# One hybrid layer: differential attention, recurrent and convolution branches, merge, feed-forward

A Trainium2 kernel in Tile, and a series of changes to it. Each change is traced through the code, then its result is given.

The kernel normalises and transposes 1024 tokens into `hT`, keeping most fp32 matmul operands as a rounded part and a remainder, and `mm3` forms three TensorE products per operand pair. Attention runs four heads of eight query blocks, and inside the block loop it runs the steps queued in `fills`: the next head's projections, the embedding product and the start of a convolution branch. The four branches are then gated and merged by `gates`, followed by the output projection, the feed-forward blocks and a final embedding gate. Working tiles come from tagged pools (38 slots of `u`, 6 of `t`, 8 of `t2`, two each of `raw`, `whi` and `wlo`), and PSUM tiles are drained by ScalarE or VectorE. The framework derives the semaphores from tile accesses; a slot is taken at a tile's first write and given back after its last access.

## The inputs

The reference program's inputs, by name, type and shape:

~~~text
x: float32 [1, 1024, 1024]
p: float32 [1, 1, 1024, 256]
rel_bias: float32 [32, 4]
g_pre_mix: float32 [1, 1024]
w_in: float32 [1, 1024, 9216]
att_lambda: float32 [1, 4, 64]
att_subnorm_g: float32 [1, 128]
lru_conv_w: float32 [1, 4, 512]
lru_conv_b: float32 [1, 512]
lru_wa: float32 [1, 8, 64, 64]
lru_ba: float32 [1, 8, 64]
lru_wx: float32 [1, 8, 64, 64]
lru_bx: float32 [1, 8, 64]
lru_lambda: float32 [1, 512]
sc_conv_w: float32 [1, 3, 512]
cf_conv_w: float32 [1, 31, 512]
cf_conv_b: float32 [1, 512]
cf_ln_g: float32 [1, 512]
cf_ln_b: float32 [1, 512]
gate_b: float32 [1, 4, 1024]
w_branch: float32 [1, 4, 512, 1024]
w_o: float32 [1, 1024, 1024]
g_post_mix: float32 [1, 1024]
g_pre_ffn: float32 [1, 1024]
w_ffn_in: float32 [1, 1024, 5632]
w_ffn_out: float32 [1, 2816, 1024]
g_post_ffn: float32 [1, 1024]
w_ple_in: float32 [1, 256, 1024]
g_ple: float32 [1, 1024]
w_ple_gate: float32 [1, 1024, 1024]
~~~

## The kernel

This version passes the check below.

~~~python
import math
from contextlib import ExitStack
import numpy as np
import concourse.bass as bass
import concourse.tile as tile
from concourse import mybir
from concourse.masks import make_identity
from concourse._compat import with_exitstack
F32 = mybir.dt.float32
F32R = mybir.dt.float32r
AF = mybir.ActivationFunctionType
ALU = mybir.AluOpType
AX = mybir.AxisListType.X
P = 128
S = 1024
D = 1024
NK = D // P
NT = S // P
HF = 512
HEADS = 4
BW = 512
NB = BW // P
HID = 2816
CF_K = 31
LAG = 2
NF = HID // P
EPS = 1e-6
LAM_INIT = 0.8 - 0.6 * math.exp(0.0)
C_Q, C_K, C_V, C_LX, C_LG, C_SB, C_SC, C_SX, C_CA, C_CG, C_GATE = [512 * i for i in range(11)]
MASKED = -8e30
U_BUFS, T_BUFS, T2_BUFS, RAW_BUFS, W_BUFS = 38, 6, 8, 2, 2
@with_exitstack
def tile_hybrid_layer(ctx: ExitStack, tc: tile.TileContext, a):
    nc = tc.nc
    x = a["x"][0]
    w_in = a["w_in"][0]
    w_br = a["w_branch"][0]
    cpool = ctx.enter_context(tc.tile_pool(name="cpool", bufs=1))
    up = ctx.enter_context(tc.tile_pool(name="up", bufs=U_BUFS))
    tp = ctx.enter_context(tc.tile_pool(name="tp", bufs=T_BUFS))
    t2 = ctx.enter_context(tc.tile_pool(name="t2", bufs=T2_BUFS))
    wp = ctx.enter_context(tc.tile_pool(name="wp", bufs=W_BUFS))
    gp = ctx.enter_context(tc.tile_pool(name="gp", bufs=2))
    sp = ctx.enter_context(tc.tile_pool(name="sp", bufs=4))
    dram = ctx.enter_context(tc.tile_pool(name="dram", bufs=1, space=bass.MemoryType.DRAM))
    serial = [0]
    def nm(s):
        serial[0] += 1
        return f"{s}_{serial[0]}"
    def utile(shape, dt, s):
        return up.tile(shape, dt, tag="u", name=nm(s))
    def ttile(n, s):
        return tp.tile([P, n], F32, tag="t", name=nm(s))
    def t2tile(s, dt=F32, shape=None):
        return t2.tile(shape or [P, HF], dt, tag="t2", name=nm(s))
    def stile(n, s):
        return sp.tile([P, n], F32, tag=f"s{n}", name=nm(s))
    def split(dst_hi, dst_lo, src, eng=None):
        nc.scalar.activation(dst_hi, src, AF.Copy)
        (eng or nc.vector).tensor_sub(dst_lo, src, dst_hi.bitcast(F32))
    ident = cpool.tile([P, P], F32, name="ident")
    make_identity(nc, ident)
    misc = cpool.tile([P, 16], F32, name="misc")
    eps_t, warm, sub_g, neglam, sp8, nsp8 = [misc[:, i:j] for i, j in ((0, 1), (1, 2), (2, 3), (3, 4), (4, 8), (8, 12))]
    nc.vector.memset(eps_t, EPS)
    nc.scalar.activation(warm, eps_t, AF.Sqrt)
    def bcast(ap, n, s, eng=None):
        g = utile([P, n], F32, s)
        (eng or nc.scalar).dma_start(g, ap.broadcast_to([P, n]))
        return g
    def rms_scale(ss, n):
        r = stile(1, "rms")
        nc.scalar.activation(r, ss, AF.Sqrt, scale=1.0 / n, bias=eps_t)
        o = stile(1, "rstd")
        nc.vector.reciprocal(o, r)
        return o
    def sumsq(src, junk):
        ss = stile(1, "ss")
        nc.scalar.activation(junk, src, AF.Square, accum_out=ss)
        return ss
    class HalfT:
        def __init__(self, s):
            self.hi = [[utile([P, 2, HF], F32R, s + "h") for _ in range(4)] for _ in range(2)]
            self.lo = [[utile([P, 2, HF], F32R, s + "l") for _ in range(4)] for _ in range(2)]
        def part(self, tab, k, c0, n):
            h = c0 // HF
            return tab[h][k // 2][:, k % 2, c0 - h * HF:c0 - h * HF + n]
        def his(self, k, c0, n):
            return self.part(self.hi, k, c0, n)
        def los(self, k, c0, n):
            return self.part(self.lo, k, c0, n)
    def transpose_in(pool, tag, src, dst, t):
        h, c0 = t // 4, (t % 4) * P
        for b in range(2):
            ps = pool.tile([P, HF], F32, tag=tag, name=nm("tr"))
            for j in range(4):
                k = 4 * b + j
                nc.tensor.transpose(ps[:, j * P:(j + 1) * P], src[:, k * P:(k + 1) * P], ident)
            v = ps.rearrange("p (g j c) -> p g j c", g=2, j=2)
            for g in range(2):
                hi = dst.hi[h][2 * b + g][:, :, c0:c0 + P]
                lo = dst.lo[h][2 * b + g][:, :, c0:c0 + P]
                split(hi, lo, v[:, g])
    def load_w(src, nk=NK, eng=None):
        raw = wp.tile([P, NK, P], F32, tag="raw", name=nm("raw"), bufs=RAW_BUFS)
        nc.sync.dma_start(raw[:, :nk, :], src.rearrange("(k p) c -> p k c", p=P))
        hi = wp.tile([P, NK, P], F32R, tag="whi", name=nm("whi"))
        lo = wp.tile([P, NK, P], F32R, tag="wlo", name=nm("wlo"))
        split(hi[:, :nk, :], lo[:, :nk, :], raw[:, :nk, :], eng)
        return hi, lo
    def load_row_w(src, shape, eng=None):
        raw = wp.tile(shape, F32, tag="raw", name=nm("raw"), bufs=RAW_BUFS)
        nc.sync.dma_start(raw, src)
        hi = wp.tile(shape, F32R, tag="whi", name=nm("whi"))
        lo = wp.tile(shape, F32R, tag="wlo", name=nm("wlo"))
        split(hi, lo, raw, eng)
        return hi, lo
    def load_row(src, shape, eng=None):
        raw = wp.tile(shape, F32, tag="raw", name=nm("raw"), bufs=RAW_BUFS)
        nc.sync.dma_start(raw, src)
        hi = utile(shape, F32R, "rwh")
        lo = utile(shape, F32R, "rwl")
        split(hi, lo, raw, eng)
        return hi, lo
    def mm3(ps, triples, start=True, stop=True):
        n = len(triples)
        for i, (lh, ll, rh, rl) in enumerate(triples):
            nc.tensor.matmul(ps, lhsT=lh, rhs=rh, start=start and i == 0, stop=False)
            nc.tensor.matmul(ps, lhsT=lh, rhs=rl, start=False, stop=False)
            nc.tensor.matmul(ps, lhsT=ll, rhs=rh, start=False, stop=stop and i == n - 1)
    def run(steps):
        for f in steps:
            f()
    mm_pools = [ctx.enter_context(tc.tile_pool(name="pmmA", bufs=2, space=bass.MemoryType.PSUM))]
    mm_next = [0]
    def mmtile(s):
        mm_next[0] += 1
        return mm_pools[mm_next[0] // 2 % len(mm_pools)].tile([P, HF], F32, tag="mm", name=nm(s))
    psA = ExitStack()
    pta = psA.enter_context(tc.tile_pool(name="ptaA", bufs=2, space=bass.MemoryType.PSUM))
    psc = psA.enter_context(tc.tile_pool(name="pscA", bufs=2, space=bass.MemoryType.PSUM))
    ed = dram.tile([S, D], F32, name="ed")
    def embed():
        w, pT = [], {}
        def turn(h):
            if not w:
                w.extend(load_row_w(a["w_ple_in"][0][k * P:(k + 1) * P, :], [P, D], nc.gpsimd) for k in range(2))
            hi, lo = utile([P, 2, HF], F32R, "pTh"), utile([P, 2, HF], F32R, "pTl")
            for t in range(2):
                pt = t2tile("pt").rearrange("p (u c) -> p u c", u=2)
                r0 = h * HF + t * 256
                nc.sync.dma_start(pt, a["p"][0, 0, r0:r0 + 256, :].rearrange("(u p) c -> p u c", p=P))
                ps = mmtile("trp")
                for k in range(2):
                    for u in range(2):
                        nc.tensor.transpose(ps[:, (2 * k + u) * P:(2 * k + u + 1) * P], pt[:, u, k * P:(k + 1) * P], ident)
                split(hi[:, :, t * 256:(t + 1) * 256], lo[:, :, t * 256:(t + 1) * 256],
                      ps.rearrange("p (k c) -> p k c", k=2))
            pT[h] = hi, lo
        def group(t, c):
            hi, lo = pT[t // 4]
            ts, cs = slice((t % 4) * P, (t % 4 + 1) * P), slice(c * HF, (c + 1) * HF)
            pe = mmtile("pe")
            mm3(pe, [(hi[:, k, ts], lo[:, k, ts], w[k][0][:, cs], w[k][1][:, cs]) for k in range(2)])
            e = t2tile("e")
            nc.scalar.activation(e, pe, AF.Copy)
            nc.scalar.dma_start(ed[t * P:(t + 1) * P, cs], e)
        steps = []
        for h in range(2):
            steps.append(lambda h=h: turn(h))
            steps += [lambda t=t, c=c: group(t, c) for t in range(4 * h, 4 * h + 4) for c in range(2)]
        return steps
    v_hl = {}
    def load_v(b, load, eng=None):
        c = C_V + b * 256
        return [load(w_in[q * 512:(q + 1) * 512, c:c + 256].rearrange("(k p) c -> p k c", p=P), [P, 4, 256], eng)
                for q in range(2)]
    def proj_v(b, t, wv):
        if t % 2 == 0:
            v_hl[b, t // 2] = utile([P, 2, 2, 2, P], F32R, "vhl")
        ps = mmtile("pv")
        mm3(ps[:, 0:256], [(hT.his(k, t * P, P), hT.los(k, t * P, P), wv[k // 4][0][:, k % 4, :],
                            wv[k // 4][1][:, k % 4, :]) for k in range(NK)])
        v = v_hl[b, t // 2][:, t % 2]
        split(v[:, :, 0, :], v[:, :, 1, :], ps[:, 0:256].rearrange("p (h c) -> p h c", c=P))
    def proj(col, evac, eng=None):
        w = []
        ps = {}
        def step(h, part):
            if not w:
                w.extend(load_w(w_in[:, col:col + P], eng=eng))
            hi, lo = w
            if part == 0:
                ps[h] = mmtile("pz")
            ks = range(part * 4, part * 4 + 4)
            mm3(ps[h], [(hi[:, k, :], lo[:, k, :], hT.his(k, h * HF, HF), hT.los(k, h * HF, HF)) for k in ks],
                part == 0, part == 1)
            if part == 1:
                evac(h, ps[h])
        return [lambda h=h, part=part: step(h, part) for h in range(2) for part in range(2)]
    def proj_qk(h, eng=None):
        qs, kh, kl = [None] * 2, [None] * 2, [None]
        own = (slice(0, 64), slice(64, P))
        def evac_q(half, ps):
            s = slice(half * HF, (half + 1) * HF)
            for m in range(2):
                if half == 0:
                    qs[m] = utile([P, S], F32R, "qs")
                r, o = own[m], own[1 - m]
                nc.scalar.activation(qs[m][r, s], ps[r], AF.Copy)
                nc.vector.tensor_sub(qs[m][o, s], ps[r], qs[m][r, s].bitcast(F32))
        def evac_k(half, ps):
            s = slice(half * HF, (half + 1) * HF)
            for m in range(2):
                if half == 0:
                    kh[m] = utile([P, S], F32R, "kh")
                    if m == 1:
                        kl[0] = utile([P, S], F32R, "kl")
            for m in range(2):
                r, o = own[m], own[1 - m]
                nc.scalar.activation(kh[m][r, s], ps[r], AF.Copy)
                nc.scalar.activation(kh[m][o, s], ps[r], AF.Copy)
                nc.vector.tensor_sub(kl[0][r, s], ps[r], kh[m][r, s].bitcast(F32))
        return (qs, kh, kl), proj(C_Q + h * P, evac_q, eng) + proj(C_K + h * P, evac_k, eng)
    def head(h, qk):
        q_st, k_hi, k_lo = qk
        state = {}
        s1a = cpool.tile([P, NT], F32, name=f"s1a_{h}")
        ssa = cpool.tile([P, NT], F32, name=f"ssa_{h}")
        def scores(i):
            W = (i + 1) * P
            near = min(W, 256)
            qs = slice(i * P, (i + 1) * P)
            def score(ps, m, c0, c1):
                r = slice(m * 64, (m + 1) * 64)
                nc.tensor.matmul(ps, lhsT=q_st[m][:, qs], rhs=k_hi[m][:, c0:c1], start=True, stop=False)
                nc.tensor.matmul(ps, lhsT=q_st[m][r, qs], rhs=k_lo[0][r, c0:c1], start=False, stop=True)
            b8 = bias8[:, h, 256 - near:256]
            ss = stile(1, "sums")
            pm = []
            def soft(row, mx, m):
                p = ttile(S, "prob")
                nc.scalar.activation(p[:, :W], row, AF.Exp, bias=mx, scale=0.125,
                                     accum_out=s1a[:, i:i + 1] if m == 0 else ss)
                pm.append(p)
            if W <= HF:
                sc = psc.tile([P, 2, HF], F32, tag="sc", name=nm("sc"))
                for m in range(2):
                    score(sc[:, m, :W], m, 0, W)
                nv = sc[:, :, W - near:W]
                nc.vector.tensor_add(nv, nv, b8[:, None, :].broadcast_to([P, 2, near]))
                mx = stile(2, "mx")
                nc.vector.tensor_reduce(mx, sc[:, :, :W], axis=AX, op=ALU.max)
                nc.vector.tensor_scalar(mx, mx, -0.125, None, op0=ALU.mult)
                for m in range(2):
                    soft(sc[:, m, :W], mx[:, m:m + 1], m)
            else:
                for m in range(2):
                    sc = psc.tile([P, 2, HF], F32, tag="sc", name=nm("sc"))
                    score(sc[:, 0, S - W:HF], m, 0, W - HF)
                    score(sc[:, 1, :], m, W - HF, W)
                    row = sc.rearrange("p b c -> p (b c)")[:, S - W:S]
                    nc.vector.tensor_add(row[:, W - near:W], row[:, W - near:W], b8)
                    mx = stile(1, "mx")
                    nc.vector.tensor_reduce(mx, row, axis=AX, op=ALU.max)
                    nc.vector.tensor_scalar(mx, mx, -0.125, None, op0=ALU.mult)
                    soft(row, mx, m)
            rs = stile(1, "rs")
            nc.vector.reciprocal(rs, ss)
            ratio = stile(1, "ratio")
            nc.vector.tensor_scalar(ratio, rs, s1a[:, i:i + 1], neglam, op0=ALU.mult, op1=ALU.mult)
            nc.vector.scalar_tensor_tensor(pm[0][:, :W], in0=pm[1][:, :W], scalar=ratio, in1=pm[0][:, :W],
                                           op0=ALU.mult, op1=ALU.add)
            return pm[0]
        def turn(i, p):
            out = []
            for g0 in range(0, i + 1, 4):
                n = min(4, i + 1 - g0)
                ps = pta.tile([P, HF], F32, tag="ta", name=nm("ptr"))
                for j in range(n):
                    nc.tensor.transpose(ps[:, j * P:(j + 1) * P], p[:, (g0 + j) * P:(g0 + j + 1) * P], ident)
                th = t2tile("pth", F32R)
                tl = t2tile("ptl", F32R)
                split(th[:, :n * P], tl[:, :n * P], ps[:, :n * P])
                out += [(th[:, j * P:(j + 1) * P], tl[:, j * P:(j + 1) * P]) for j in range(n)]
            return out
        def weigh(i, pt):
            av = pta.tile([P, HF], F32, tag="ta", name=nm("av"))
            for kb, (ph, pl) in enumerate(pt):
                v = v_hl[h // 2, kb // 2][:, kb % 2, h % 2]
                nc.tensor.matmul(av[:, 0:256], lhsT=ph, rhs=v, start=kb == 0, stop=False)
                nc.tensor.matmul(av[:, 0:256], lhsT=pl, rhs=v, start=False, stop=kb == i)
            if i == 0:
                state["o"] = utile([P, NT, P], F32, "oall")
            o = state["o"][:, i, :]
            nc.scalar.activation(o, av[:, 0:P], AF.Copy)
            nc.vector.tensor_add(o, o, av[:, P:256])
            junk = t2tile("junk")
            nc.scalar.activation(junk[:, 0:P], o, AF.Square, accum_out=ssa[:, i:i + 1])
        def finish():
            oall = state["o"]
            r1 = stile(8, "r1")
            nc.vector.reciprocal(r1, s1a)
            f = stile(8, "f")
            nc.vector.tensor_mul(f, ssa, r1)
            nc.vector.tensor_mul(f, f, r1)
            nc.scalar.activation(f, f, AF.Sqrt, scale=1.0 / P, bias=eps_t)
            f2 = stile(8, "f2")
            nc.vector.reciprocal(f2, f)
            nc.vector.tensor_mul(f2, f2, r1)
            nc.vector.tensor_mul(oall, oall, f2[:, :, None].broadcast_to([P, NT, P]))
            y = utile([P, S], F32, "ya")
            for b in range(2):
                ps = pta.tile([P, HF], F32, tag="ta", name=nm("otr"))
                for j in range(4):
                    nc.tensor.transpose(ps[:, j * P:(j + 1) * P], oall[:, 4 * b + j, :], ident)
                nc.scalar.activation(y[:, b * HF:(b + 1) * HF], ps, AF.Copy, scale=sub_g)
            return y
        return scores, turn, weigh, finish
    def attention(qk, fills):
        heads, y, ended = {}, [], 0
        def scores(n):
            h, i = divmod(n, NT)
            if i == 0:
                heads[h] = head(h, qk[h])
            return heads[h][0](i)
        prob = {0: scores(0)}
        for n in range(HEADS * NT):
            h, i = divmod(n, NT)
            done, todo = fills[h]
            if n + 1 < HEADS * NT:
                prob[n + 1] = scores(n + 1)
            pt = heads[h][1](i, prob.pop(n))
            if i < done:
                run(todo[len(todo) * i // done:len(todo) * (i + 1) // done])
            heads[h][2](i, pt)
            if i == 1 and h > 0:
                y.append(heads[h - 1][3]())
        y.append(heads[HEADS - 1][3]())
        return y
    merged = [None] * NK
    mT = []
    def gates(b, y, first=False, last=False, between=None):
        if last:
            mT.append(HalfT("mT"))
        for d in range(NK):
            gh, gl = load_w(w_in[:, C_GATE + b * D + d * P:C_GATE + b * D + (d + 1) * P])
            bh, bl = load_w(w_br[b][:, d * P:(d + 1) * P], NB)
            if first:
                merged[d] = utile([P, S], F32, "mrg")
            gs = []
            for h in range(2):
                pg = mmtile("pg")
                mm3(pg, [(gh[:, k, :], gl[:, k, :], hT.his(k, h * HF, HF), hT.los(k, h * HF, HF)) for k in range(NK)])
                g = gp.tile([P, HF], F32, tag="g", name=nm("gate"))
                nc.scalar.activation(g, pg, AF.Sigmoid, bias=gvec[:, b * NK + d:b * NK + d + 1])
                gs.append(g)
            for h in range(2):
                s = slice(h * HF, (h + 1) * HF)
                g = gs[h]
                pb = mmtile("pb")
                mm3(pb, [(bh[:, k, :], bl[:, k, :], y[k][0][:, s], y[k][1][:, s]) for k in range(NB)])
                if first:
                    nc.vector.tensor_mul(merged[d][:, s], pb, g)
                else:
                    nc.vector.tensor_mul(g, pb, g)
                    nc.vector.tensor_add(merged[d][:, s], merged[d][:, s], g)
                if last:
                    split(mT[0].his(d, h * HF, HF), mT[0].los(d, h * HF, HF), merged[d][:, s])
                if between is not None:
                    between(2 * d + h)
    def conv(c, src, name, bias, j, K, t0, n, ops=None):
        def tap(k):
            sh = K - 1 - k
            a0 = max(t0, sh)
            if a0 >= t0 + n:
                return
            o = c[:, a0 - t0:n]
            nc.vector.scalar_tensor_tensor(o, in0=src[:, a0 - sh:t0 + n - sh], scalar=cv(name, j, k), in1=o,
                                           op0=ALU.mult, op1=ALU.add)
        def first():
            if bias is None:
                nc.vector.tensor_scalar(c, src[:, t0:t0 + n], cv(name, j, K - 1), None, op0=ALU.mult)
            else:
                nc.vector.tensor_scalar(c, src[:, t0:t0 + n], cv(name, j, K - 1), cv(bias, j),
                                        op0=ALU.mult, op1=ALU.add)
        return [first] + [lambda k=k: tap(k) for k in range(K - 1)]
    cf_u = []
    def cf_proj():
        def tile_steps(j):
            sg = []
            def evac_g(h, ps):
                if h == 0:
                    cf_u.append(utile([P, S], F32, "cfu"))
                g = t2tile("cfg")
                nc.scalar.activation(g, ps, AF.Sigmoid)
                sg.append(g)
            def evac_a(h, ps):
                nc.vector.tensor_mul(cf_u[j][:, h * HF:(h + 1) * HF], ps, sg[h])
            return proj(C_CG + j * P, evac_g, nc.gpsimd) + proj(C_CA + j * P, evac_a, nc.gpsimd)
        return sum([tile_steps(j) for j in range(NB)], [])
    def cf_norm(c):
        y, rstd = [], []
        for h in range(2):
            s = slice(h * HF, (h + 1) * HF)
            sm = t2tile("sum")
            nc.vector.tensor_add(sm, c[0][:, s], c[1][:, s])
            for j in range(2, NB):
                nc.vector.tensor_add(sm, sm, c[j][:, s])
            mu = pta.tile([P, HF], F32, tag="ta", name=nm("mu"))
            nc.tensor.matmul(mu, lhsT=ones, rhs=sm, start=True, stop=True)
            var = pta.tile([P, HF], F32, tag="tr", name=nm("var"))
            sv = t2tile("sumsq")
            for j in range(NB):
                nc.vector.tensor_sub(c[j][:, s], c[j][:, s], mu)
                sq = t2tile("sq") if j else sv
                nc.scalar.activation(sq, c[j][:, s], AF.Square)
                if j:
                    nc.vector.tensor_add(sv, sv, sq)
            nc.tensor.matmul(var, lhsT=ones, rhs=sv, start=True, stop=True)
            sd = t2tile("sd")
            nc.scalar.activation(sd, var, AF.Sqrt, bias=eps_t)
            r = t2tile("rstd")
            nc.vector.reciprocal(r, sd)
            rstd.append(r)
        for j in range(NB):
            y.append((utile([P, S], F32R, "cyh"), utile([P, S], F32R, "cyl")))
            for h in range(2):
                s = slice(h * HF, (h + 1) * HF)
                nc.vector.tensor_mul(c[j][:, s], c[j][:, s], rstd[h])
                nc.scalar.activation(c[j][:, s], c[j][:, s], AF.Silu, scale=cv("cf_ln_g", j), bias=cv("cf_ln_b", j))
                split(y[j][0][:, s], y[j][1][:, s], c[j][:, s])
        return y
    def lru():
        bds = utile([P, 2, NB, P], F32, "bd")
        nc.gpsimd.memset(bds, 0.0)
        for n, name in enumerate(("lru_wa", "lru_wx")):
            wv = a[name][0].rearrange("(j two) i o -> two i j o", two=2)
            for e in range(2):
                nc.scalar.dma_start(bds[e * 64:(e + 1) * 64, n, :, e * 64:(e + 1) * 64], wv[e])
        bdh, bdl = utile([P, 2, NB, P], F32R, "bdh"), utile([P, 2, NB, P], F32R, "bdl")
        split(bdh, bdl, bds)
        ys = []
        def proj_tile(j):
            zx = ttile(S, "lzx")
            def evac_x(h, ps):
                nc.scalar.activation(zx[:, h * HF:(h + 1) * HF], ps, AF.Copy)
            run(proj(C_LX + j * P, evac_x))
            gl = []
            def evac_g(h, ps):
                g = t2tile("lgelu")
                nc.scalar.activation(g, ps, AF.Gelu_apprx_tanh)
                gl.append(g)
            run(proj(C_LG + j * P, evac_g))
            return zx, gl
        def recur(j, zx, gl):
            y = utile([P, S], F32, "ly")
            ys.append(y)
            xc = ttile(S, "lxc")
            r, ig, a2 = [ttile(S, nmx) for nmx in ("lr", "li", "la2")]
            xs = [[t2tile("lxs", F32R) for _ in range(2)] for _ in range(2)]
            hv = [slice(0, HF), slice(HF, S)]
            run(conv(xc, zx, "lru_conv_w", "lru_conv_b", j, 4, 0, S))
            for h in range(2):
                split(xs[h][0], xs[h][1], xc[:, hv[h]])
                for n, dst, bias, tag in ((0, r, "lru_ba", "ta"), (1, ig, "lru_bx", "tr")):
                    ps = pta.tile([P, HF], F32, tag=tag, name=nm("pr"))
                    mm3(ps, [(bdh[:, n, j, :], bdl[:, n, j, :], xs[h][0], xs[h][1])])
                    nc.scalar.activation(dst[:, hv[h]], ps, AF.Sigmoid, bias=cv(bias, j))
            nc.vector.tensor_mul(xc, ig, xc)
            nc.scalar.activation(ig, r, AF.Tanh, scale=sp8[:, j:j + 1])
            nc.scalar.activation(r, r, AF.Exp, scale=nsp8[:, j:j + 1])
            nc.scalar.activation(a2, r, AF.Square)
            nc.vector.scalar_tensor_tensor(a2, in0=a2, scalar=1.0, in1=ig, op0=ALU.add, op1=ALU.mult)
            nc.scalar.activation(a2, a2, AF.Sqrt)
            nc.vector.tensor_mul(xc, xc, a2)
            nc.vector.tensor_tensor_scan(zx, r, xc, 0.0, ALU.mult, ALU.add)
            for h in range(2):
                nc.vector.tensor_mul(y[:, hv[h]], gl[h], zx[:, hv[h]])
        cur = proj_tile(0)
        for j in range(1, NB):
            nxt = proj_tile(j)
            recur(j - 1, *cur)
            cur = nxt
        return ys, lambda: recur(NB - 1, *cur)
    def sconv(ys):
        def tile_steps(j):
            cx = ttile(S, "scx")
            y = utile([P, S], F32, "sy")
            ys.append(y)
            cs = []
            def evac_c(h, ps):
                c = t2tile("scc")
                nc.scalar.activation(c, ps, AF.Copy)
                cs.append(c)
            def evac_x(h, ps):
                nc.vector.tensor_mul(cx[:, h * HF:(h + 1) * HF], ps, cs[h])
            def evac_b(h, ps):
                c = t2tile("scv")
                run(conv(c, cx, "sc_conv_w", None, j, 3, h * HF, HF))
                nc.vector.tensor_mul(y[:, h * HF:(h + 1) * HF], ps, c)
            return proj(C_SC + j * P, evac_c) + proj(C_SX + j * P, evac_x) + proj(C_SB + j * P, evac_b)
        return [lambda j=j: tile_steps(j) for j in range(NB)]
    def split_all(ys):
        out = []
        for y in ys:
            hi, lo = utile([P, S], F32R, "ysh"), utile([P, S], F32R, "ysl")
            for h in range(2):
                s = slice(h * HF, (h + 1) * HF)
                split(hi[:, s], lo[:, s], y[:, s])
            out.append((hi, lo))
        return out
    def load_x(t):
        xt = utile([P, D], F32, "xt")
        nc.sync.dma_start(xt, x[t * P:(t + 1) * P, :])
        return xt
    ps = psc.tile([P, HF], F32, tag="sc", name=nm("warm"))
    for _ in range(32):
        nc.tensor.transpose(ps[:, 0:P], ident, ident)
    xts = [load_x(0)]
    g_bc = bcast(a["g_pre_mix"], D, "g_pre_mix", nc.sync)
    tab = cpool.tile([P, 8], F32, name="tab")
    nc.scalar.dma_start(tab[0:32, 0:4], a["rel_bias"])
    nc.scalar.dma_start(tab[0:32, 4:8], a["rel_bias"][31:32, :].broadcast_to([32, 4]))
    hot = t2tile("hot")
    nc.scalar.dma_start(hot[0:32, 0:384], a["bucket_hot"])
    xts += [load_x(t) for t in range(1, 4)]
    rows = t2tile("rows")
    nc.vector.memset(rows, 0.0)
    rows2 = t2tile("rows2")
    nc.vector.memset(rows2[:, :P], 0.0)
    hT = HalfT("hT")
    qk = {}
    qk[0], st = proj_qk(0)
    wv = None
    for t in range(NT):
        xt = xts[t]
        xn = ttile(D, "xn")
        r = rms_scale(sumsq(xt, xn), D)
        for c in range(2 if t == 0 else 1):
            cs = slice(c * HF, (c + 1) * HF) if t == 0 else slice(0, D)
            nc.vector.scalar_tensor_tensor(xn[:, cs], in0=xt[:, cs], scalar=r, in1=g_bc[:, cs], op0=ALU.mult, op1=ALU.mult)
        transpose_in(pta, "ta", xn, hT, t)
        if t == 0:
            wv = load_v(0, load_row)
        if t == 1:
            xts += [load_x(u) for u in range(4, NT)]
        if t >= 1:
            proj_v(0, t - 1, wv)
        if t == 5:
            run(st[0:2] + st[4:6])
    proj_v(0, NT - 1, wv)
    run(st[2:4] + st[6:8])
    tdf = stile(4, "tdf")
    nc.vector.tensor_sub(tdf[0:32], tab[0:32, 0:4], tab[0:32, 4:8])
    nc.vector.tensor_scalar(tdf[0:32], tdf[0:32], 8.0, None, op0=ALU.mult)
    trep = t2tile("trep").rearrange("p (h c) -> p h c", c=P)
    nc.vector.tensor_copy(trep[0:32], tdf[0:32, :, None].broadcast_to([32, HEADS, P]))
    bscr = dram.tile([P, HEADS, 384], F32, name="bscr")
    for g in range(2):
        rv = ttile(768, "rv").rearrange("p (h c) -> p h c", c=384)
        nc.vector.memset(rv[:, :, 256:384], MASKED)
        ps = psc.tile([P, 2, HF], F32, tag="sc", name=nm("pb"))
        for u in range(2):
            nc.tensor.matmul(ps[:, u, 0:256], lhsT=trep[0:32, 2 * g + u, :], rhs=hot[0:32, 0:256], start=True, stop=True)
        nc.vector.tensor_copy(rv[:, :, 0:256], ps[:, :, 0:256])
        nc.scalar.dma_start(bscr[:, 2 * g:2 * g + 2, :], rv)
    bias8 = utile([P, HEADS, 256], F32, "bias8")
    skew = bass.AP(tensor=bscr.tensor, offset=bscr.offset + 127, ap=[[HEADS * 384 - 1, P], [384, HEADS], [1, 256]])
    nc.scalar.dma_start(bias8, skew)
    vecs = [("lru_conv_w", 4), ("lru_conv_b", 1), ("lru_ba", 1), ("lru_bx", 1), ("lru_lambda", 1),
            ("sc_conv_w", 3), ("cf_conv_w", 31), ("cf_conv_b", 1), ("cf_ln_g", 1), ("cf_ln_b", 1)]
    pos, r0 = {}, 0
    for name, n in vecs:
        src = a[name]
        if name in ("lru_ba", "lru_bx"):
            src = src.rearrange("o b w -> o (b w)")
        elif n > 1:
            src = src[0]
        nc.scalar.dma_start(rows[r0:r0 + n, :], src)
        pos[name] = r0
        r0 += n
    NV = r0
    nc.scalar.dma_start(rows2[0:32, 0:P], a["gate_b"][0].rearrange("b (d c) -> (b d) c", c=P))
    nc.scalar.dma_start(rows2[32:33, 0:P], a["att_subnorm_g"])
    cvec = cpool.tile([P, 4, NV], F32, name="cvec")
    ps = psc.tile([P, HF], F32, tag="sc", name=nm("tr"))
    for j in range(4):
        nc.tensor.transpose(ps[:, j * P:(j + 1) * P], rows[:, j * P:(j + 1) * P], ident)
    nc.vector.tensor_copy(cvec, ps.rearrange("p (j c) -> p j c", c=P)[:, :, 0:NV])
    gvec = cpool.tile([P, 33], F32, name="gvec")
    ps = psc.tile([P, HF], F32, tag="sc", name=nm("tr"))
    nc.tensor.transpose(ps[:, 0:P], rows2[:, 0:P], ident)
    nc.vector.tensor_copy(gvec, ps[:, 0:33])
    nc.vector.tensor_scalar(sub_g, gvec[:, 32:33], 1.0 - LAM_INIT, None, op0=ALU.mult)
    def cv(name, j, k=0):
        return cvec[:, j, pos[name] + k:pos[name] + k + 1]
    lv = t2tile("lv")
    nc.scalar.dma_start(lv[:, 0:256], a["att_lambda"].rearrange("o f d -> o (f d)").broadcast_to([P, 256]))
    lq = t2tile("lq")
    lv4 = lv[:, 0:256].rearrange("p (f d) -> p f d", d=64)
    lq2 = lq[:, 0:128].rearrange("p (f d) -> p f d", d=64)
    nc.vector.tensor_mul(lq2, lv4[:, 0::2, :], lv4[:, 1::2, :])
    lsum = stile(2, "lsum")
    nc.vector.tensor_reduce(lsum, lq2, axis=AX, op=ALU.add)
    lexp = stile(2, "lexp")
    nc.scalar.activation(lexp, lsum, AF.Exp)
    nc.vector.tensor_scalar(neglam, lexp[:, 1:2], lexp[:, 0:1], LAM_INIT, op0=ALU.subtract, op1=ALU.subtract)
    lam4 = cvec[:, :, pos["lru_lambda"]]
    z = stile(4, "z")
    nc.vector.tensor_scalar(z, lam4, -1.0, None, op0=ALU.mult)
    za = stile(4, "za")
    nc.vector.tensor_tensor(za, lam4, z, op=ALU.min)
    ez = stile(4, "ez")
    nc.scalar.activation(ez, za, AF.Exp)
    den = stile(4, "den")
    nc.vector.tensor_scalar(den, ez, 2.0, None, op0=ALU.add)
    q4 = stile(4, "q4")
    nc.vector.reciprocal(q4, den)
    at = cpool.tile([P, 4], F32, name="at")
    nc.vector.tensor_mul(at, ez, q4)
    at2 = cpool.tile([P, 4], F32, name="at2")
    nc.vector.tensor_mul(at2, at, at)
    ser = cpool.tile([P, 4], F32, name="ser")
    nc.vector.memset(ser, 1.0 / 19.0)
    for d in (17, 15, 13, 11, 9, 7, 5, 3, 1):
        nc.vector.tensor_mul(ser, ser, at2)
        nc.vector.tensor_scalar(ser, ser, 1.0 / d, None, op0=ALU.add)
    nc.vector.tensor_mul(ser, ser, at)
    zp = stile(4, "zp")
    nc.vector.tensor_scalar(zp, z, 0.0, 0.5, op0=ALU.max, op1=ALU.mult)
    nc.vector.tensor_add(ser, ser, zp)
    nc.vector.tensor_scalar(sp8, ser, 16.0, None, op0=ALU.mult)
    nc.vector.tensor_scalar(nsp8, ser, -16.0, None, op0=ALU.mult)
    ones = cpool.tile([P, P], F32, name="ones")
    nc.vector.memset(ones, 1.0 / BW)
    fills = []
    for h in range(1, HEADS):
        qk[h], f = proj_qk(h, nc.gpsimd)
        fills.append([7, f])
    cfp = cf_proj()
    fills.append([8, [lambda i=i: cf_early(i) for i in range(24)]])
    wv1 = []
    cf, taps = [], []
    def conv_some(n):
        while n > 0:
            if not taps:
                if len(cf) == NB:
                    return
                j = len(cf)
                cf.append(utile([P, S], F32, "cfc"))
                taps.extend(conv(cf[j], cf_u[j], "cf_conv_w", "cf_conv_b", j, CF_K, 0, S))
            taps.pop(0)()
            n -= 1
    def cf_early(i):
        cfp[8 + i]()
        conv_some(1)
    def step_v(t):
        if t == 0:
            wv1.extend(load_v(1, load_row_w, nc.gpsimd))
        proj_v(1, t, wv1)
    fills[0][1] += embed()
    fills[1][1] += [lambda t=t: step_v(t) for t in range(NT)]
    fills[2][1] += cfp[:8]
    y_att = attention(qk, fills)
    psA.close()
    psB = ExitStack()
    mm_pools.append(psB.enter_context(tc.tile_pool(name="pmmB", bufs=2, space=bass.MemoryType.PSUM)))
    mm_next[0] = -1
    pta = psB.enter_context(tc.tile_pool(name="ptaB", bufs=2, space=bass.MemoryType.PSUM))
    gates(0, split_all(y_att), first=True, between=lambda n: conv_some(4))
    y_sc = []
    steps = [st for f in sconv(y_sc)[:3] for st in f()]
    for st in steps:
        st()
        conv_some(1)
    conv_some(NB * CF_K)
    y_cf = cf_norm(cf)
    run(sconv(y_sc)[3]())
    gates(3, y_cf)
    y_sc = split_all(y_sc)
    y_lru, lru_end = lru()
    gates(2, y_sc, between=lambda n: lru_end() if n == 1 else None)
    gates(1, split_all(y_lru), last=True)
    wo = [load_row(a["w_o"][0][k * P:(k + 1) * P, :], [P, D]) for k in range(NK)]
    g_post = bcast(a["g_post_mix"], D, "g_post_mix")
    g_pre = bcast(a["g_pre_ffn"], D, "g_pre_ffn")
    x1d = dram.tile([S, D], F32, name="x1d")
    m = mT[0]
    h2T = HalfT("h2T")
    for t in range(NT):
        ts = slice(t * P, (t + 1) * P)
        xt = ttile(D, "xres")
        nc.sync.dma_start(xt, x[ts, :])
        ss2 = stile(2, "ss2")
        pss = []
        for c in range(2):
            cs = slice(c * HF, (c + 1) * HF)
            ps = mmtile("po")
            mm3(ps, [(m.his(k, t * P, P), m.los(k, t * P, P), wo[k][0][:, cs], wo[k][1][:, cs]) for k in range(NK)])
            junk = t2tile("junk")
            nc.scalar.activation(junk, ps, AF.Square, accum_out=ss2[:, c:c + 1])
            pss.append(ps)
        ss = stile(1, "ss")
        nc.vector.tensor_add(ss, ss2[:, 0:1], ss2[:, 1:2])
        r = rms_scale(ss, D)
        for c in range(2):
            cs = slice(c * HF, (c + 1) * HF)
            o = t2tile("on")
            nc.vector.scalar_tensor_tensor(o, in0=pss[c], scalar=r, in1=g_post[:, cs], op0=ALU.mult, op1=ALU.mult)
            nc.vector.tensor_add(xt[:, cs], xt[:, cs], o)
        nc.sync.dma_start(x1d[ts, :], xt)
        hn = ttile(D, "hn")
        r = rms_scale(sumsq(xt, hn), D)
        nc.vector.scalar_tensor_tensor(hn, in0=xt, scalar=r, in1=g_pre, op0=ALU.mult, op1=ALU.mult)
        transpose_in(pta, "tr", hn, h2T, t)
    acc = [None] * NT
    w1 = a["w_ffn_in"][0]
    w2 = a["w_ffn_out"][0]
    chunks = [list(range(c, min(c + 2, NF))) for c in range(0, NF, 2)]
    def ffn_in(f):
        gh, gl = load_w(w1[:, f * P:(f + 1) * P])
        uh, ul = load_w(w1[:, HID + f * P:HID + (f + 1) * P])
        hh = utile([P, S], F32R, "fh")
        hl = utile([P, S], F32R, "fl")
        for h in range(2):
            s = slice(h * HF, (h + 1) * HF)
            pg = mmtile("fg")
            mm3(pg, [(gh[:, k, :], gl[:, k, :], h2T.his(k, h * HF, HF), h2T.los(k, h * HF, HF)) for k in range(NK)])
            g = t2tile("fsilu")
            nc.scalar.activation(g, pg, AF.Silu)
            pu = mmtile("fu")
            mm3(pu, [(uh[:, k, :], ul[:, k, :], h2T.his(k, h * HF, HF), h2T.los(k, h * HF, HF)) for k in range(NK)])
            nc.vector.tensor_mul(g, pu, g)
            split(hh[:, s], hl[:, s], g)
        return hh, hl
    def ffn_out(ci, hid, wts):
        first, last = ci == 0, ci == len(chunks) - 1
        n = len(hid)
        for t in range(NT):
            ts = slice(t * P, (t + 1) * P)
            if first:
                acc[t] = utile([P, D], F32, "acc")
            for c in range(2):
                cs = slice(c * HF, (c + 1) * HF)
                ps = pta.tile([P, HF], F32, tag="tr" if c == 1 and not last else "ta", name=nm("fo"))
                mm3(ps, [(hid[i][0][:, ts], hid[i][1][:, ts], wts[i][0][:, cs], wts[i][1][:, cs]) for i in range(n)])
                if first:
                    nc.scalar.activation(acc[t][:, cs], ps, AF.Copy)
                else:
                    nc.vector.tensor_add(acc[t][:, cs], acc[t][:, cs], ps)
            if last:
                if t < 2:
                    wpg.extend(load_row(a["w_ple_gate"][0][k * P:(k + 1) * P, :], [P, D]) for k in range(4 * t, 4 * t + 4))
                ffn_post(t)
                if t >= LAG:
                    ple(t - LAG)
        if last:
            for t in range(NT - LAG, NT):
                ple(t)
    h3 = []
    def ffn_post(t):
        ts = slice(t * P, (t + 1) * P)
        x1 = ttile(D, "x1")
        nc.sync.dma_start(x1, x1d[ts, :])
        hn = ttile(D, "hn3")
        r = rms_scale(sumsq(acc[t], hn), D)
        nc.vector.scalar_tensor_tensor(acc[t], in0=acc[t], scalar=r, in1=g_post2, op0=ALU.mult, op1=ALU.mult)
        nc.vector.tensor_add(acc[t], acc[t], x1)
        r = rms_scale(sumsq(acc[t], hn), D)
        nc.vector.scalar_tensor_tensor(hn, in0=acc[t], scalar=r, in1=g_ple, op0=ALU.mult, op1=ALU.mult)
        hh = utile([P, NK, P], F32R, "h3h")
        hl = utile([P, NK, P], F32R, "h3l")
        for b in range(2):
            ps = pta.tile([P, HF], F32, tag="tr", name=nm("tr3"))
            for j in range(4):
                k = 4 * b + j
                nc.tensor.transpose(ps[:, j * P:(j + 1) * P], hn[:, k * P:(k + 1) * P], ident)
            v = ps.rearrange("p (j c) -> p j c", c=P)
            split(hh[:, 4 * b:4 * b + 4, :], hl[:, 4 * b:4 * b + 4, :], v)
        h3.append((hh, hl))
    out = a["out"][0]
    def ple(t):
        ts = slice(t * P, (t + 1) * P)
        hh, hl = h3[t]
        e = ttile(D, "e")
        nc.sync.dma_start(e, ed[ts, :])
        cuts = [0, HF, D] if t < NT - 1 else [0, HF, HF + 256, D]
        for c0, c1 in zip(cuts, cuts[1:]):
            cs, n = slice(c0, c1), c1 - c0
            pg = mmtile("pgate")[:, :n]
            mm3(pg, [(hh[:, k, :], hl[:, k, :], wpg[k][0][:, cs], wpg[k][1][:, cs]) for k in range(NK)])
            g = t2tile("pgs")[:, :n]
            nc.scalar.activation(g, pg, AF.Sigmoid)
            nc.vector.tensor_mul(g, e[:, cs], g)
            nc.vector.tensor_add(acc[t][:, cs], acc[t][:, cs], g)
            nc.sync.dma_start(out[ts, cs], acc[t][:, cs])
    pend = None
    for ci, fs in enumerate(chunks):
        hid = [ffn_in(fs[0])]
        if pend is not None:
            ffn_out(*pend)
        hid += [ffn_in(f) for f in fs[1:]]
        wts = [load_row(w2[f * P:(f + 1) * P, :], [P, D]) for f in fs]
        pend = (ci, hid, wts)
    g_post2 = bcast(a["g_post_ffn"], D, "g_post_ffn")
    g_ple = bcast(a["g_ple"], D, "g_ple")
    wpg = []
    ffn_out(*pend)
    psB.close()
_INS = ["x", "p", "rel_bias", "g_pre_mix", "w_in", "att_lambda", "att_subnorm_g", "lru_conv_w", "lru_conv_b",
        "lru_wa", "lru_ba", "lru_wx", "lru_bx", "lru_lambda", "sc_conv_w", "cf_conv_w", "cf_conv_b", "cf_ln_g",
        "cf_ln_b", "gate_b", "w_branch", "w_o", "g_post_mix", "g_pre_ffn", "w_ffn_in", "w_ffn_out", "g_post_ffn",
        "w_ple_in", "g_ple", "w_ple_gate"]
def bucket_hot():
    n = 255 - np.arange(384)
    nf = np.maximum(n, 1).astype(np.float32)
    large = 16 + (np.log(nf / np.float32(16)) / np.float32(math.log(8.0)) * np.float32(16)).astype(np.int32)
    b = np.where(n < 16, n, np.minimum(large, 31))
    return ((np.arange(32)[:, None] == b[None, :]) & (n >= 0)[None, :]).astype(np.float32)
def kernel(**inputs):
    import concourse.bacc as _bacc
    from concourse.bass_utils import run_bass_kernel_spmd as _run
    nc = _bacc.Bacc("TRN2", target_bir_lowering=False, num_devices=1, dynamic_dma_scratch_size=1024)
    arrays, aps = {}, {}
    for name in _INS:
        arr = np.ascontiguousarray(inputs[name])
        arrays[f"in_{name}_dram"] = arr
        aps[name] = nc.dram_tensor(f"in_{name}_dram", arr.shape, mybir.dt.from_np(arr.dtype), kind="ExternalInput").ap()
    hot = bucket_hot()
    arrays["bucket_hot_dram"] = hot
    aps["bucket_hot"] = nc.dram_tensor("bucket_hot_dram", hot.shape, F32, kind="ExternalInput").ap()
    aps["out"] = nc.dram_tensor("out_0_dram", (1, S, D), F32, kind="ExternalOutput").ap()
    with tile.TileContext(nc) as tc:
        tile_hybrid_layer(tc, aps)
    r = _run(nc, [arrays], core_ids=[0])
    return r.results[0]["out_0_dram"]
~~~

## The check

Each version is built for the chip and then run in the instruction-level simulator with its race detector on. The run must end, and the outputs must be finite and agree with the reference within bounds. A version can fail by a data race (a PSUM bank conflict among them), a semaphore race, a deadlock, NaN or inf, wrong values, a read of memory that it has not written, or a refusal by the build. The simulator fills memory that was never written with NaN and refuses most reads of bytes that still belong to an earlier tile. Tile gives a tile its slot at its first write; tiles of one tag take their slots in the order in which the code first writes them, while other ready work may be reordered; a deadlock over slots is found when the kernel is built.

## Change 1, to the kernel above

~~~diff
--- before.py
+++ after.py
@@ -418,10 +418,11 @@
                 if j:
                     nc.vector.tensor_add(sv, sv, sq)
             nc.tensor.matmul(var, lhsT=ones, rhs=sv, start=True, stop=True)
-            sd = t2tile("sd")
-            nc.scalar.activation(sd, var, AF.Sqrt, bias=eps_t)
+            rv = t2tile("rvar")
+            nc.vector.tensor_scalar(rv, var, EPS, None, op0=ALU.add)
+            nc.vector.reciprocal(rv, rv)
             r = t2tile("rstd")
-            nc.vector.reciprocal(r, sd)
+            nc.scalar.activation(r, rv, AF.Sqrt)
             rstd.append(r)
         for j in range(NB):
             y.append((utile([P, S], F32R, "cyh"), utile([P, S], F32R, "cyl")))
~~~

The change makes cf_norm compute rstd as the square root of the reciprocal of var plus EPS, instead of the reciprocal of a square root biased by eps_t. Two things are to be checked: whether the new order of operations, with its in-place reciprocal on rv, yields the same finite rstd, and whether t2 has slots for rv and r while the first half's rstd stays live.

`sv` is a sum of squares and every entry of `ones` is 1/512, so `var` is never negative. `tensor_scalar` adds EPS = 1e-6, the reciprocal is then at most 1e6, and its square root is at most 1000. The square root of 1/(var + EPS) equals 1 over the square root of var + EPS, so `r` holds the same quantity and is finite. The in-place reciprocal reads and writes the same elements of `rv`, and the accesses to `rv` order all three instructions. The Trainium skill's page "PSUM — Partial Sum Buffer" permits VectorE one tensor input from PSUM, and `var` is the only one here.

Each half writes `sm`, `sv`, three `sq`, `rv` and `r` in t2. `sm` ends at the `mu` matmul, each `sq` at its add, `sv` at the `var` matmul, and `rv` at the Sqrt. The `scc` and `scv` tiles of the earlier `steps` have had their last reads. In the second half the first `r`, `rv` and the new `r` are live together: three of eight slots. Both rstd tiles end at the products with `c[j]`.

Verdict: it passes the check.

Result: the version passed the check.

## Change 2, to the kernel above

~~~diff
--- before.py
+++ after.py
@@ -514,9 +514,6 @@
         xt = utile([P, D], F32, "xt")
         nc.sync.dma_start(xt, x[t * P:(t + 1) * P, :])
         return xt
-    ps = psc.tile([P, HF], F32, tag="sc", name=nm("warm"))
-    for _ in range(32):
-        nc.tensor.transpose(ps[:, 0:P], ident, ident)
     xts = [load_x(0)]
     g_bc = bcast(a["g_pre_mix"], D, "g_pre_mix", nc.sync)
     tab = cpool.tile([P, 8], F32, name="tab")
@@ -524,6 +521,8 @@
     nc.scalar.dma_start(tab[0:32, 4:8], a["rel_bias"][31:32, :].broadcast_to([32, 4]))
     hot = t2tile("hot")
     nc.scalar.dma_start(hot[0:32, 0:384], a["bucket_hot"])
+    em = embed()
+    run(em[:1])
     xts += [load_x(t) for t in range(1, 4)]
     rows = t2tile("rows")
     nc.vector.memset(rows, 0.0)
@@ -541,6 +540,7 @@
             cs = slice(c * HF, (c + 1) * HF) if t == 0 else slice(0, D)
             nc.vector.scalar_tensor_tensor(xn[:, cs], in0=xt[:, cs], scalar=r, in1=g_bc[:, cs], op0=ALU.mult, op1=ALU.mult)
         transpose_in(pta, "ta", xn, hT, t)
+        run(em[1 + 4 * t:1 + 4 * (t + 1)])
         if t == 0:
             wv = load_v(0, load_row)
         if t == 1:
@@ -549,6 +549,7 @@
             proj_v(0, t - 1, wv)
         if t == 5:
             run(st[0:2] + st[4:6])
+    em = em[1 + 4 * NT:]
     proj_v(0, NT - 1, wv)
     run(st[2:4] + st[6:8])
     tdf = stile(4, "tdf")
@@ -659,7 +660,7 @@
         if t == 0:
             wv1.extend(load_v(1, load_row_w, nc.gpsimd))
         proj_v(1, t, wv1)
-    fills[0][1] += embed()
+    fills[0][1] += em
     fills[1][1] += [lambda t=t: step_v(t) for t in range(NT)]
     fills[2][1] += cfp[:8]
     y_att = attention(qk, fills)
~~~

The change drops the warm-up transposes, runs embed's first step after the load of hot, and runs its remaining steps four per pass of the token loop instead of during attention. Two things are to be checked: whether embed releases both whi and wlo slots before proj_qk's load_w at t == 5, and whether t2 serves pt and e while hot, rows and rows2 are held.

`embed()` builds 18 steps, and `w`, filled by two `load_row_w` calls in index 0, is read last by index 17. Pass `t` runs `em[1 + 4 * t:1 + 4 * (t + 1)]`: passes 0 to 3 cover indices 1 to 16 and pass 4 runs index 17. The next request for `whi` or `wlo` is `load_w` inside `run(st[0:2] + st[4:6])` at `t == 5`, since `load_v(0, load_row)` writes its halves to `u`. Both slots of each tag are back by then in code order. `em[33:]` is empty, so no step is left for attention.

`hot`, `rows` and `rows2` hold three of the eight t2 slots through the loop. The remaining five serve `pt`, which ends at its four transposes, and `e`, which ends at its DMA to `ed`. Neither waits for a t2 tile written after it, so each slot returns.

For `u`, four `pT` tiles, eight `xt`, `g_bc`, sixteen of `hT`, four of `wv` and four `vhl` make 37 of 38 with nothing released. The five tiles of `proj_qk(0)` follow six finished `xt` and both finished `pT` pairs.

Verdict: it passes the check.

Result: the version passed the check.

## Change 3, on top of change 2

~~~diff
--- before.py
+++ after.py
@@ -510,20 +510,24 @@
                 split(hi[:, s], lo[:, s], y[:, s])
             out.append((hi, lo))
         return out
-    def load_x(t):
-        xt = utile([P, D], F32, "xt")
+    def load_x(t, xt=None):
+        if xt is None:
+            xt = utile([P, D], F32, "xt")
         nc.sync.dma_start(xt, x[t * P:(t + 1) * P, :])
         return xt
-    xts = [load_x(0)]
-    g_bc = bcast(a["g_pre_mix"], D, "g_pre_mix", nc.sync)
+    xts = [utile([P, D], F32, "xt") for _ in range(4)]
+    g_bc = utile([P, D], F32, "g_pre_mix")
+    em = embed()
+    run(em[:1])
+    load_x(0, xts[0])
+    nc.sync.dma_start(g_bc, a["g_pre_mix"].broadcast_to([P, D]))
     tab = cpool.tile([P, 8], F32, name="tab")
     nc.scalar.dma_start(tab[0:32, 0:4], a["rel_bias"])
     nc.scalar.dma_start(tab[0:32, 4:8], a["rel_bias"][31:32, :].broadcast_to([32, 4]))
     hot = t2tile("hot")
     nc.scalar.dma_start(hot[0:32, 0:384], a["bucket_hot"])
-    em = embed()
-    run(em[:1])
-    xts += [load_x(t) for t in range(1, 4)]
+    for t in range(1, 4):
+        load_x(t, xts[t])
     rows = t2tile("rows")
     nc.vector.memset(rows, 0.0)
     rows2 = t2tile("rows2")
~~~

The change creates the first four xt tiles and g_bc up front, runs embed's first step ahead of their loads, and fills them through load_x's new argument and a direct DMA. Two things are to be checked: whether the u tiles, first written in an order unlike their creation order, all get slots, and whether each of xts and g_bc is loaded before the token loop reads it.

A `utile` call takes no slot; the first write does. In code order the first `u` writes are the `pT` pair in `turn(0)`, then `xts[0]`, `g_bc` and `xts[1]` to `xts[3]`: seven of 38. After them come sixteen `hT` tiles, four `wv` halves, four more `xt`, four `vhl` and the second `pT` pair, which totals 37 with nothing released. The five tiles of `proj_qk(0)` begin at `t == 5`, after the last reads of `xts[0]` to `xts[5]` and, since index 17 runs in pass 4, of both `pT` pairs. At most 32 are then live, so every first write finds a slot.

`load_x(0, xts[0])`, the DMA into `g_bc` and the loop over 1 to 3 all stand above the token loop, and each fills its whole [P, D] tile. `xts[4]` to `xts[7]` are appended at `t == 1` through the `xt is None` branch. Each reader of these tiles depends on the DMA that wrote it.

The two `pt` tiles now precede `hot` in t2 and end at their transposes, leaving all eight slots available.

Verdict: it passes the check.

Result: the version passed the check.

## Change 4, on top of change 2

~~~diff
--- before.py
+++ after.py
@@ -514,6 +514,8 @@
         xt = utile([P, D], F32, "xt")
         nc.sync.dma_start(xt, x[t * P:(t + 1) * P, :])
         return xt
+    em = embed()
+    run(em[:1])
     xts = [load_x(0)]
     g_bc = bcast(a["g_pre_mix"], D, "g_pre_mix", nc.sync)
     tab = cpool.tile([P, 8], F32, name="tab")
@@ -521,8 +523,6 @@
     nc.scalar.dma_start(tab[0:32, 4:8], a["rel_bias"][31:32, :].broadcast_to([32, 4]))
     hot = t2tile("hot")
     nc.scalar.dma_start(hot[0:32, 0:384], a["bucket_hot"])
-    em = embed()
-    run(em[:1])
     xts += [load_x(t) for t in range(1, 4)]
     rows = t2tile("rows")
     nc.vector.memset(rows, 0.0)
@@ -540,7 +540,7 @@
             cs = slice(c * HF, (c + 1) * HF) if t == 0 else slice(0, D)
             nc.vector.scalar_tensor_tensor(xn[:, cs], in0=xt[:, cs], scalar=r, in1=g_bc[:, cs], op0=ALU.mult, op1=ALU.mult)
         transpose_in(pta, "ta", xn, hT, t)
-        run(em[1 + 4 * t:1 + 4 * (t + 1)])
+        run(em[1 + 6 * t:1 + 6 * (t + 1)])
         if t == 0:
             wv = load_v(0, load_row)
         if t == 1:
@@ -549,7 +549,7 @@
             proj_v(0, t - 1, wv)
         if t == 5:
             run(st[0:2] + st[4:6])
-    em = em[1 + 4 * NT:]
+    em = em[1 + 6 * NT:]
     proj_v(0, NT - 1, wv)
     run(st[2:4] + st[6:8])
     tdf = stile(4, "tdf")
~~~

The change moves embed's first step ahead of the first load_x and runs six of its remaining steps, rather than four, per pass of the token loop. Two things are to be checked: whether the u slots hold both pT pairs beside xts, g_bc, hT and wv, and whether the t2 and mm slots taken by the denser groups are freed without waiting on later work.

Six steps per pass give indices 1 to 6 in pass 0, 7 to 12 in pass 1 and 13 to 17 in pass 2. `turn(1)` is index 9, after index 8, the last reader of the first `pT` pair. Counting both pairs as held throughout, the `u` tiles are four `pT`, eight `xt`, `g_bc`, sixteen `hT`, four `wv` and four `vhl`: 37 of 38. The five of `proj_qk(0)` come at `t == 5`, when six `xt` and all four `pT` have been read for the last time. The `u` slots suffice.

Each `pe` takes one of two `mm` slots and is released by `nc.scalar.activation(e, pe, AF.Copy)`. That copy needs a t2 slot; `hot`, `rows` and `rows2` hold three and five rotate. Each `e` is released by its own DMA to `ed`. A `trp` tile ends at its `split`, and a `pt` at its transposes. None of these four releases waits for a later step.

`w` is read last in pass 2, so both `whi` and both `wlo` slots are free before `load_w` at `t == 5`.

Verdict: it passes the check.

Result: the version passed the check.

## Change 5, on top of change 2

~~~diff
--- before.py
+++ after.py
@@ -514,6 +514,8 @@
         xt = utile([P, D], F32, "xt")
         nc.sync.dma_start(xt, x[t * P:(t + 1) * P, :])
         return xt
+    em = embed()
+    run(em[:1])
     xts = [load_x(0)]
     g_bc = bcast(a["g_pre_mix"], D, "g_pre_mix", nc.sync)
     tab = cpool.tile([P, 8], F32, name="tab")
@@ -521,8 +523,6 @@
     nc.scalar.dma_start(tab[0:32, 4:8], a["rel_bias"][31:32, :].broadcast_to([32, 4]))
     hot = t2tile("hot")
     nc.scalar.dma_start(hot[0:32, 0:384], a["bucket_hot"])
-    em = embed()
-    run(em[:1])
     xts += [load_x(t) for t in range(1, 4)]
     rows = t2tile("rows")
     nc.vector.memset(rows, 0.0)
@@ -540,7 +540,7 @@
             cs = slice(c * HF, (c + 1) * HF) if t == 0 else slice(0, D)
             nc.vector.scalar_tensor_tensor(xn[:, cs], in0=xt[:, cs], scalar=r, in1=g_bc[:, cs], op0=ALU.mult, op1=ALU.mult)
         transpose_in(pta, "ta", xn, hT, t)
-        run(em[1 + 4 * t:1 + 4 * (t + 1)])
+        run(em[1 + 5 * t:1 + 5 * (t + 1)])
         if t == 0:
             wv = load_v(0, load_row)
         if t == 1:
@@ -549,7 +549,7 @@
             proj_v(0, t - 1, wv)
         if t == 5:
             run(st[0:2] + st[4:6])
-    em = em[1 + 4 * NT:]
+    em = em[1 + 5 * NT:]
     proj_v(0, NT - 1, wv)
     run(st[2:4] + st[6:8])
     tdf = stile(4, "tdf")
~~~

The change moves embed's first step ahead of the first load_x and runs five of its remaining steps, rather than four, per pass of the token loop. Two things are to be checked: whether t2 can serve turn's pt and the groups' e tiles while hot, rows and rows2 stay held, and whether the u slots taken first by pT leave room for xts, hT and wv.

`hot`, `rows` and `rows2` keep three of eight t2 slots until after the token loop. The two `pt` tiles of `turn(0)` are written before all three and end at their transposes. Pass 1 runs indices 6 to 10, so the two `pt` of `turn(1)` at index 9 fall among `e` tiles of groups. Each `e` ends at its DMA to `ed`, and each `pt` at transposes into an `mm` tile that `split` drains. The five remaining slots turn over with no wait on code further down.

`pT[0]` takes the first two of 38 `u` slots. Adding the second pair, eight `xt`, `g_bc`, sixteen `hT`, four `wv` and four `vhl` gives 37 with no release counted. `proj_qk(0)` adds five at `t == 5`, by which point six `xt` and both pairs are finished, so room remains.

Index 17 runs in pass 3, which ends the reads of `w`. Both `whi` and both `wlo` slots are free for the two `load_w` calls at `t == 5`, and `em[41:]` is empty.

Verdict: it passes the check.

Result: the version passed the check.

## Change 6, to the kernel above

~~~diff
--- before.py
+++ after.py
@@ -659,7 +659,8 @@
         if t == 0:
             wv1.extend(load_v(1, load_row_w, nc.gpsimd))
         proj_v(1, t, wv1)
-    fills[0][1] += embed()
+    em = embed()
+    fills[0][1][:] = fills[0][1][:4] + em[:1] + fills[0][1][4:] + em[1:]
     fills[1][1] += [lambda t=t: step_v(t) for t in range(NT)]
     fills[2][1] += cfp[:8]
     y_att = attention(qk, fills)
~~~

The change places embed's first step between the fourth and fifth projection steps of fills[0], and leaves the other embed steps after the projections. Two things are to be checked: whether load_w for the K projection can get whi and wlo slots while embed's w is held for later groups, and whether the pT tiles keep u slots until those groups run.

`fills[0][1]` now holds 26 steps: Q's four at 0–3, `turn(0)` at 4, K's four at 5–8, then the other embed steps. With `done` equal to 7, block `i == 1` runs indices 3 to 6. `turn(0)` calls `load_row_w` twice, so `w` takes both `whi` slots, and the groups behind K are its readers. K's first step calls `load_w`; its `raw` is filled, but `nc.scalar.activation(dst_hi, src, AF.Copy)` needs a third `whi` slot.

That slot waits for the groups. Each group first writes a `pe` tile of tag `mm`, and `mm` tiles are first written in code order, so K's `pz` must come first. The matmul writing `pz` reads the missing `whi`, and the circle is closed. Behind it, K's `raw` cannot be released, head 2's Q weights take the other `raw` slot, and the DMA of its K weights in `load_w` waits too.

The `u` tiles do not decide: sixteen `hT`, four `vhl`, ten for two heads, `bias8`, `oall` and four `pT` make 36 of 38. The build ends in a deadlock over `whi`.

Verdict: it deadlocks.

Result: the version deadlocked.

~~~text
DeadlockException: Deadlock detected!
Tile whi_180_1027 (needed by I-1029, InstActivation from kernel.py::59) is waiting for a slot of tag 'whi' of pool 'wp' (bufs=2); all of that tag's slots are held by whi_168_995, whi_171_1001.
Tile raw_367_1800 (needed by I-1801, InstDMACopy from kernel.py::106) is waiting for a slot of tag 'raw' of pool 'wp' (bufs=2); all of that tag's slots are held by raw_179_1025, raw_329_1641.
If the tiles on a line above must be live at the same time, raise bufs= for their tag or give some of them another tag.
  line 835, in kernel: with tile.TileContext(nc) as tc:
~~~
